# A change to a kernel

A Trainium2 kernel in raw Bass. Each change is traced through the code before it is run; then its result is given, and at the end why.

## The inputs

From the reference program:

~~~python
D_MODEL = 1024
BATCH = 1
SEQ = 512
DEPTH = 2
GRID_W = 64
CTX_LEN = 256
HEAD_DIM = 64
GROUP_W = D_MODEL // 4
N_HEADS = GROUP_W // HEAD_DIM
N_KV_HEADS = N_HEADS // 2
GQ = N_HEADS // N_KV_HEADS
KV_W = N_KV_HEADS * HEAD_DIM
IN_W = 5 * GROUP_W + 2 * (GROUP_W + 2 * KV_W)
SHORT_CONV = 3
CONF_CONV = 31
WINDOW = 128
Q_BLOCK = 128
N_EXPERTS = 16
EXPERT_FF = D_MODEL
CAPACITY_FACTOR = 2
ROPE_THETA = 10000.0
EPS = 1e-6
DEPTH_2 = 1
GDN_HEADS = 4
GDN_HEAD_DIM = 128
GDN_WIDTH = GDN_HEADS * GDN_HEAD_DIM
CONV_WIDTH = 4
CHUNK = 64
SWA_HEADS = 8
SWA_HEAD_DIM = 64
SWA_WIDTH = SWA_HEADS * SWA_HEAD_DIM
DILATED_CONFIGS = ((128, 1), (512, 4), (2048, 16))
BAND_BLOCK = 128
MIX_WIDTH = GDN_WIDTH + SWA_WIDTH
IN_SIZES = (3 * GDN_WIDTH, GDN_WIDTH, GDN_HEADS, GDN_HEADS, SWA_WIDTH, SWA_WIDTH, SWA_WIDTH)
IN_COLS = sum(IN_SIZES)
IN_SPLITS = tuple(int(c) for c in np.cumsum(IN_SIZES)[:-1])
D_FF = 2816
FFN_CONV_WIDTH = 3
RMS_EPS = 1e-6
L2_EPS = 1e-6
def setup_inputs(seed=0):
    out = dict(first_inputs(seed))
    for name, value in second_inputs(seed + 1).items():
        if name != "x":
            out[name + "_2"] = value
    return out
def setup_inputs(seed=0):
    import zlib
    import numpy as np
    out = dict(_drawn_inputs(seed))
    spreads = {}
    factors = {'ada_b': 2.932,
     'norm1_g': 6.313,
     'norm2_g': 6.537,
     'conv_b_b': 64.0,
     'conv_ln_g': 200.0,
     'conv_ln_b': 200.0,
     'sink': 8.0,
     'q_norm_g': 57.565,
     'k_norm_g': 179.969,
     'final_g': 4.461,
     'ln1_2': 3.564,
     'gdn_norm_2': 6.349,
     'ln2_2': 11.122,
     'ln_f_2': 21.485}
    for name, (base, spread) in spreads.items():
        noise = np.random.default_rng([zlib.crc32(name.encode()), seed]).standard_normal(out[name].shape)
        drawn = base * np.exp(spread * noise) if base else spread * noise
        out[name] = __import__('jax').numpy.asarray(drawn.astype(out[name].dtype))
    for name, factor in factors.items():
        out[name] = (out[name] * factor).astype(out[name].dtype)
    return out
~~~

## The kernel

This version passes the check below. Parts that the changes do not touch are left out, as marked.

~~~python
import numpy as np
import concourse.bass as bass
from concourse import mybir
from contextlib import ExitStack
F32 = mybir.dt.float32
F32R = mybir.dt.float32r
U32 = mybir.dt.uint32
ALU = mybir.AluOpType
ACT = mybir.ActivationFunctionType
AX = mybir.AxisListType
D = 1024
NRING = 3
# ... lines 13 to 17 left out
EPS = 1e-6
V_C, V_CC = 0, 8
V_L = 16
V_ADA, V_N1, V_N2, V_CA, V_CB, V_CBB, V_LG, V_LB, V_LN = 0, 48, 56, 64, 70, 132, 134, 136, 138
V_LN1, V_LN2, V_CQ, V_FC = V_L + 2 * V_LN, V_L + 2 * V_LN + 8, V_L + 2 * V_LN + 16, V_L + 2 * V_LN + 64
NVEC = V_FC + 66
R_GDN, R_SINK, R_QK = 0, 128, 136
NROW = R_QK + 768
C_ID, C_ONE, C_MP, C_MN, C_IOTA, C_ROPE, C_LEV, C_CAU = 0, 128, 256, 384, 512, 576, 1088, 1984
# ... lines 27 to 30 left out
        self.sem, self.n, self.at, self.sure = sem, 0, {}, False
# ... lines 32 to 49 left out
class Ring:
    def __init__(self, slots, freed):
        self.slots, self.freed, self.i = slots, freed, -1
    def take(self, *free):
        self.i += 1
        k, before = self.slots[self.i % len(self.slots)], {}
        for b in k:
            for done, name in self.freed.get(b, ()):
                before[done] = max(before.get(done, 0), done[name])
            self.freed[b] = free
        return k, [(done.sem, n) for done, n in before.items()]
# ... lines 61 to 68 left out
def weight_steps():
# ... lines 70 to 75 left out
        for k0, nj, c0, cw in halves:
# ... lines 77 to 90 left out
    def ada(l, units):
        for u in units:
            add("ada_w", (l,), 0, 8, u * 512, 512, "raw")
# ... lines 94 to 105 left out
        for half in (0, 512):
# ... lines 107 to 132 left out
    for half in (0, 512):
        for k0 in (512, 0) if half == 0 else (0, 512):
# ... lines 135 to 139 left out
        for half in (0, 512):
# ... lines 141 to 143 left out
    for st in steps[mix:mix + LOOK + 1]:
# ... lines 145 to 158 left out
        for st in ld["steps"]:
# ... lines 160 to 166 left out
    next(ld for ld in loads if ld["slot"] == NRING)["rows"] = True
    next(ld for ld in loads if ld["slot"] == NRING and ld["lead"][0])["sums"] = True
    next(ld for ld in loads[third:] if ld["slot"] == NRING)["scratch"] = True
    ahead, done = [], 0
    for used in range(len(steps)):
        now = []
# ... lines 173 to 184 left out
def span(m, t):
    if t >= 4:
        return 0, 0
    return (max(0, t - 1), min(4, t + 2)) if m == 0 else (0, 4)
def groups(m, t, h):
    b0, b1 = span(m, t)
    return (2 * (b1 - b0 + 2) + 3) // 4
def attention_plan(l, need_ctx):
    T = 6
# ... lines 194 to 221 stand in the diff
                yield
            plan.append(("scale", s))
            yield
        plan.append(("sigmoid",))
        yield
        for s in parts:
            plan.append(("gate", s))
            yield
        while len(keys) < T:
            yield
# ... lines 232 to 302 stand in the diff
    pieces = [(s, None) for s in parts]
    pieces += [(s, (j, i)) for j in range(31) if j != 15 for s in parts for i in range(2)]
    return pieces, 5 * len(parts) - (1 if need_ctx else 0)
def experts_plan(need_ctx):
    T = 6 if need_ctx else 4
    plan, late, work = [], [], []
# ... lines 309 to 360 left out
        for half in range(2):
# ... lines 362 to 375 left out
        for _ in range((2, 0)[q] if need_ctx else (0, 2)[q]):
# ... lines 377 to 421 left out
    plan = []
    later = [("col", n, c) for n in ("qb", "kb") for c in range(4)] + [("tok", n, k) for n in ("vb", "z") for k in (0, 2, 4, 6)]
    units = (4, 5, 6, 7, 0, 1, 2, 3)
# ... lines 425 to 475 left out
def program(nc, vecs, rows, frow, heads, consts, hconst, bias, x, ctxt, ada_w, w_in, w_out, router,
            w_gate, w_up, w_down, w_in2, w_out2, w_gate2, w_up2, w_down2, out):
    with ExitStack() as es:
# ... lines 479 to 482 left out
        VEC = sb("VEC", 128, NVEC)
        ROW = sb("ROW", 128, NROW)
        CON = sb("CON", 128, NCONST)
        RT_W = sb("ROUTER", 128, 2, 8, 32)
        X = sb("X", 128, 6, D)
# ... lines 488 to 494 left out
        SM = sb("SM", 128, 512)
# ... lines 496 to 507 left out
        VECY, TM0, TM1 = sb("VECY", 128, 1024)[:, :], sb("TM0", 128, 512)[:, :], sb("TM1", 128, 512)[:, :]
        PS = es.enter_context(nc.psum_tensor("PS", [128, 4096], F32))
        IDN, ONE = CON[:, C_ID:C_ID + 128], CON[:, C_ONE:C_ONE + 128]
# ... lines 511 to 519 left out
        P, A, V, G = Done(pe), Done(act), Done(dve), Done(pool)
        N_CONSTS = 16 * 3
        def ar(off, *dims):
            return shaped(AR, off, dims)
        def rf(off, *dims):
            return shaped(RF, off, dims)
# ... lines 526 to 551 left out
            return h.rearrange("p (j n) -> p j n", j=nj), lo.rearrange("p (j n) -> p j n", j=nj)
        where = {}
        def held(*key):
# ... lines 555 to 580 stand in the diff
        GATE1 = [ar(6144, 1024), ar(9216, 1024)]
        TMPB = [ar(7168, 512), ar(7680, 512), ar(8448, 512), ar(10240, 512)]
        SSD = SM[:, 16:52].rearrange("p (t h) -> p t h", h=6)
# ... lines 584 to 600 left out
        def streams(l):
            return ((0, 0, 4), (1, 4, 2))
# ... lines 603 to 708 left out
        def tensor(e):
            todo, freed = iter(steps), {}
            every = Ring([(i,) for i in range(8)], freed)
            def bank(ring, key, *free):
                k, before = ring.take(*free)
                for s, n in before:
                    e.wait_ge(s, n)
                where[key] = k
                return held(*key)
# ... lines 718 to 733 left out
            def ada(ring, l, u, q):
                if q == 3:
                    o = bank(ring, ("adat", l, u), (V, ("mods", l, u)))
                    e.wait_ge(act, A["adarow", l, u])
                    for c in range(4):
                        ins = e.matmul(o[:, 2 * c:2 * c + 2], ROW4[:, 128 * c:128 * c + 128], SEL[:, 0:2], start=True, stop=True)
                    ins.then_inc(pe, P(("adat", l, u)))
                    return
                if q == 0:
                    bank(ring, ("ada", l, u), (A, ("adarow", l, u)))
                o = held("ada", l, u)
                st, w, _ = weights()
                for i in range(4):
                    ins = e.matmul(o[32 * i:32 * i + 32, :], S32[:, st["k0"] + i, :], w[:, i, :], start=q == 0, stop=q == 1)
                ins.then_inc(pe, P(("w", st["i"]), ("adaq", l, u, q)))
# ... lines 749 to 765 left out
            def project(l, need_ctx):
                parts = [(0, 0, 512)] + ([(1, 512, 256)] if need_ctx else [])
# ... lines 768 to 793 left out
                for m in range(2):
                    for t in range(6):
                        where["pm", l, m, t] = None
                    for _ in range(4):
                        st, h, lo = weights()
                        for t in range(6):
# ... lines 800 to 807 left out
                                ins = e.matmul(o, HTL[:, j, z], h[:, i, a0:512], start=False, stop=j == 7)
                            names = [("pm", l, m, t)] if st["k0"] == 6 else []
                            if t == 5:
# ... lines 811 to 816 stand in the diff
                o = bank(ring, ("qkT", l, m, t), (A, ("qkT", l, m, t)))
                if m:
                    e.wait_ge(pool, G["rt", l, m, t])
                else:
                    e.wait_ge(dve, V["rt", l, m, t])
                for i in range(i0, 3):
                    ins = e.transpose(o[:, 128 * i:128 * i + 128], rt[:, 128 * i:128 * i + 128], IDN)
                ins.then_inc(pe, P(("qkT", l, m, t)))
            def spread(ring, l, m, s, half, tmp):
                o = bank(ring, ("spread", l, m, s, half), (A, ("spread", l, m, s, half)))
                for c in range(4):
                    e.wait_ge(dve, V["diag", l, m, s, half, c])
# ... lines 829 to 886 stand in the diff
                        some = [(r, b) for r in range(2) for b in range(nb)][4 * g:4 * g + 4]
                        o = bank(small, ("eT", l, i, g), (A, ("eT", l, i, g)))
                        e.wait_ge(act, A["exp", l, i + some[-1][0]])
# ... lines 890 to 905 stand in the diff
                        blocks = [*range(b0, b1), 4, 5]
# ... lines 907 to 917 stand in the diff
                        for r in range(2):
                            ins = e.matmul(o[64 * r:64 * r + 64, 128:256],
                                           STATS[(i - 1 + r) % 6][:, 2:3].to_broadcast([128, 64]), IDN, start=True, stop=True)
                        ins.then_inc(pe, P(("pv", l, i)))
# ... lines 922 to 928 left out
            def route(l, need_ctx):
                T = 6 if need_ctx else 4
# ... lines 931 to 966 left out
            def experts(l, need_ctx):
                main, side = Ring([(i,) for i in range(6)], freed), Ring([(6,), (7,)], freed)
                final = Ring([(i,) for i in range(8)], freed)
                T, n_ = (6, 96) if need_ctx else (4, 64)
# ... lines 971 to 1309 left out
        def scalar(e):
# ... lines 1311 to 1326 left out
            def ada(l, u, q):
                if q < 2:
                    weights()
                elif q == 2:
                    e.wait_ge(pe, P["adaq", l, u, 1])
                    if u or l:
                        e.wait_ge(pe, P["adat", *((l, u - 1) if u else (0, 11))])
                    e.activation(ROW4, held("ada", l, u), ACT.Copy).then_inc(act, A(("adarow", l, u)))
            def preload(fn, c):
                e.activation(SM[0:1, c:c + 1], CON[0:1, C_ONE:C_ONE + 1], fn)
            def square(dst, key, t, src, c):
# ... lines 1338 to 1348 left out
            def split_hidden(l, s):
                e.wait_ge(dve, V["msc", l, 0])
                z, n = ((slice(0, 512), 512), (slice(512, 768), 256))[s]
                for j in range(8):
                    if s:
                        e.wait_ge(pe, P["hTc", l, j // 2])
                        src = held("hTc", l, j // 2)[:, 256 * (j % 2):256 * (j % 2) + 256]
                    else:
                        e.wait_ge(pe, P["hT", l, j, 0])
                        src = held("hT", l, j, 0)
# ... lines 1359 to 1363 left out
            def project(l, need_ctx):
                parts = [(0, 0, 512)] + ([(1, 512, 256)] if need_ctx else [])
# ... lines 1366 to 1373 left out
                                     ).then_inc(act, A(("pf", l, f, s)))
                    if not need_ctx and f == COLUMNS[2]:
                        split_hidden(l, 1)
# ... lines 1377 to 1387 stand in the diff
                if m == t == 0:
                    e.wait_ge(pe, P["pm", l, 1, 5])
                e.activation(QKT[m][:, i0:3, 128 * t:128 * t + 128],
                             held("qkT", l, m, t)[:, 128 * i0:384].rearrange("p (a b) -> p a b", b=128), ACT.Copy
                             ).then_inc(act, A(("qkT", l, m, t)))
            def spread(l, m, s, half, dst, *before):
                e.wait_ge(pe, P["spread", l, m, s, half, 3])
                for sm, n in before:
                    e.wait_ge(sm, n)
                e.activation(dst[:, 512 * half:512 * half + 512], held("spread", l, m, s, half), ACT.Copy
                             ).then_inc(act, A(("spread", l, m, s, half)))
            def attend(l, need_ctx):
# ... lines 1400 to 1438 stand in the diff
                        for j in range(2):
                            e.activation(YHI[j][:, z], YT[:, j, z], ACT.Copy).then_inc(act, A(("yhi", l, j)))
                    elif what == "spread" and k[0] == 2:
                        _, s, half = k
                        spread(l, 2, s, half, GATE1[s], (dve, V["gated", l, 1 if need_ctx else 0, 1]))
                    elif what == "exp":
                        i, m, t, h = k
# ... lines 1446 to 1452 stand in the diff
                            e.wait_ge(pe, P["pv", l, i - 6 + (i + 1) % 2])
                        e.activation(eb[:, 0:wl + 256], score(l, i, wl)[2], ACT.Exp, bias=st[:, 1:2],
                                     scale=0.125, accum_out=st[:, 2:3]).then_inc(act, A(("exp", l, i)))
                        if m == 0:
# ... lines 1457 to 1471 stand in the diff
                        n1 = 128 * min(4, 2 * nb - 4 * g)
                        e.wait_ge(pe, P["eT", l, i, g])
                        if i > 2:
                            e.wait_ge(pe, P["pv", l, i - 3])
                        e.activation(ETP[i // 2 % 2][:, 512 * g:512 * g + n1], held("eT", l, i, g)[:, 0:n1], ACT.Copy
                                     ).then_inc(act, A(("eT", l, i, g)))
# ... lines 1478 to 1487 left out
            def mix_out(l):
                z = slice(0, 512 if l else 768)
                e.wait_ge(dve, V["attended", l])
                for j in range(2, 8):
                    src = YT[:, j, z] if j < 4 else YT2[:, j - 4, z]
# ... lines 1493 to 1498 left out
            def route(l, need_ctx):
                T = 6 if need_ctx else 4
# ... lines 1501 to 1511 left out
            def experts(l, need_ctx):
                T, n_ = (6, 96) if need_ctx else (4, 64)
# ... lines 1514 to 1816 left out
        def vector(e):
# ... lines 1818 to 1827 left out
            def ada(l, u, q):
                if q < 2:
                    weights()
                    return
                if q < 4:
                    return
                qv = V_L + l * V_LN + V_ADA + 4 * u
                m_ = MODS2[:, l, 4 * u:4 * u + 4, :]
                e.wait_ge(pe, P["adat", l, u])
                b4 = held("adat", l, u)[:, 0:8].rearrange("p (c s) -> p c s", s=2)
                e.tensor_tensor(m_, b4, VEC[:, qv:qv + 4].unsqueeze(2).to_broadcast([128, 4, 2]), ALU.add
                                ).then_inc(dve, V(("mods", l, u)))
                for i, (s, n) in enumerate(((1, V_N1), (4, V_N2))):
                    if u == 2 * s + 1:
                        g = VEC[:, V_L + l * V_LN + n:V_L + l * V_LN + n + 8].unsqueeze(2).to_broadcast([128, 8, 2])
                        e.wait_ge(dve, V.n)
                        e.scalar_tensor_tensor(MSC2[:, l, i, :, :], MODS2[:, l, 8 * s:8 * s + 8, :], 1.0, g, ALU.add,
                                               ALU.mult).then_inc(dve, V(("msc", l, i)))
# ... lines 1846 to 1878 left out
            def project(l, need_ctx):
                parts = [(0, 0, 512)] + ([(1, 512, 256)] if need_ctx else [])
                vb = V_L + l * V_LN
                pieces, each = conv_plan(need_ctx)
                taps = {}
                def convolve_some():
                    for s, tap in pieces[:each]:
                        t0, n = ((0, 512), (512, 256))[s]
                        if tap is None:
                            e.wait_ge(dve, V["glu", l, 1, s])
                            for i in range(2):
                                w = vb + V_CB + 30 + i
                                e.tensor_scalar(YT[:, 2 + i, t0:t0 + n], UB[:, i, t0:t0 + n], VEC[:, w:w + 1],
                                                VEC[:, vb + V_CBB + i:vb + V_CBB + i + 1], ALU.mult, ALU.add
                                                ).then_inc(dve, V())
                                taps[s, i] = V.n
                        else:
                            j, i = tap
                            d, w = j - 15, vb + V_CB + 2 * j + i
                            lo, hi = max(0, -d), min(n, n - d)
                            y = YT[:, 2 + i, t0 + lo:t0 + hi]
                            e.wait_ge(dve, taps[s, i])
                            e.scalar_tensor_tensor(y, UB[:, i, t0 + lo + d:t0 + hi + d], VEC[:, w:w + 1], y, ALU.mult, ALU.add
                                                   ).then_inc(dve, V(*([("conv", l, s)] if (j, i) == (30, 1) else [])))
                            taps[s, i] = V.n
                    del pieces[:each]
# ... lines 1905 to 1921 left out
                for i in range(2):
                    for s, t0, n in parts:
# ... lines 1924 to 1926 left out
                        e.tensor_scalar(y[:, t0:t0 + n], u_[:, t0:t0 + n], w1, None, ALU.mult).then_inc(dve, V())
# ... lines 1928 to 1933 left out
                        e.wait_ge(dve, V.n)
                        e.tensor_tensor(y[:, t0:t0 + n], y[:, t0:t0 + n], AB[:, i, t0:t0 + n], ALU.mult
                                        ).then_inc(dve, V(("conva", l, i, s)))
# ... lines 1937 to 1946 stand in the diff
                rt = RTC[t]
                src = QKV[:, t, 512 * m + 64 * h0:512 * m + 384]
                sv = src.rearrange("p (h d) -> p h d", d=64)
                if half == 0:
                    e.wait_ge(act, A["qkv", l, m, 5])
# ... lines 1952 to 1972 left out
                else:
# ... lines 1974 to 1977 left out
                    e.tensor_copy(rt[:, 256:384], QKV[:, t, 512 * m + 256:512 * m + 384]).then_inc(dve, V(("rt", l, m, t)))
            def spread(l, m, s, half, tmp, *before):
                for c in range(4):
                    j = 4 * half + c
                    if half or s:
                        e.wait_ge(pe, P["spread", l, m, *((s, 0) if half else (0, 1)), c])
                    for sm, n in before:
                        e.wait_ge(sm, n)
                    e.tensor_scalar(tmp[c], IDN, MODS2[:, l, 8 * m + j, s:s + 1], None, ALU.mult
                                    ).then_inc(dve, V(("diag", l, m, s, half, c)))
# ... lines 1988 to 2024 stand in the diff
                        e.wait_ge(act, A["std", l])
                        e.reciprocal(CH[:, 0, z], CH[:, 0, z]).then_inc(dve, V())
                    elif what == "scale":
                        s, = k
                        z = (slice(0, 512), slice(512, 768))[s]
                        for i in range(2):
                            y = YT[:, 2 + i, z]
# ... lines 2032 to 2047 stand in the diff
                            e.wait_ge(act, A["yhi", l, j])
                            e.tensor_tensor(YLO[j][:, z], YT[:, j, z], YHI[j][:, z].bitcast(F32), ALU.subtract
                                            ).then_inc(dve, V(("ylo", l, j)))
                    elif what == "spread" and k[0] == 0:
                        spread(l, 2, *k[1:], [TM0[:, 128 * c:128 * c + 128] for c in range(4)])
                    elif what == "rowmax":
                        i, m, t, h = k
                        b0, b1 = span(m, t)
                        wl = 128 * (b1 - b0)
# ... lines 2057 to 2065 left out
                        if i > 5:
                            e.wait_ge(act, A["exp", l, i - 6])
                        e.tensor_reduce(st[:, 0:1], sc, AX.X, ALU.max).then_inc(dve, V())
                        e.wait_ge(dve, V.n)
                        if m == 0:
                            e.tensor_scalar(st[:, 1:2], st[:, 0:1], -0.125, NS[:, h:h + 1], ALU.mult, ALU.min
                                            ).then_inc(dve, V(("neg", l, i)))
                        else:
                            e.tensor_scalar(st[:, 1:2], st[:, 0:1], -0.125, None, ALU.mult).then_inc(dve, V(("neg", l, i)))
                    elif what == "sum":
                        i, m, t, h = k
# ... lines 2077 to 2083 stand in the diff
                        e.reciprocal(st[:, 2:3], st[:, 2:3]).then_inc(dve, V(("sum", l, i)))
                    elif what == "part":
                        i, m, t, h = k
                        o = held("pv", l, i)
                        e.wait_ge(act, A["pv", l, i])
                        e.tensor_tensor(YT2[:, 2 * m + h % 2, 128 * t:128 * t + 128], o[:, 0:128], SHARE[i // 2 % 2],
                                        ALU.mult).then_inc(dve, V(("pv", l, i)))
                V.at["attended", l] = V.n
            def mix_out(l, need_ctx):
                nt, n_tmp = (6 if need_ctx else 4), 0
                for j in range(2, 8):
                    src = YT[:, j, 0:128 * nt] if j < 4 else YT2[:, j - 4, 0:128 * nt]
# ... lines 2096 to 2120 left out
            def route(l, need_ctx):
                T = 6 if need_ctx else 4
# ... lines 2123 to 2132 left out
                    e.tensor_copy(PARTS[:, 512:768], held("parts", l, 1)[:, 0:256]).then_inc(dve, V(("parts", l, 1)))
# ... lines 2134 to 2210 left out
                            e.tensor_copy(IDX[0:64, 1:2], o[0:64, 48:49]).then_inc(dve, V(("index", l, g)))
# ... lines 2212 to 2446 left out
                        e.tensor_tensor(os_, os_, Z[:, t, :], ALU.mult).then_inc(dve, V(("gated", t)))
# ... lines 2448 to 2597 left out
                e.tensor_copy(rt[:, 256:384], QKV[:, t, 768:896]).then_inc(pool, G(("rt", l, 1, t)))
# ... lines 2599 to 2793 left out
~~~

## The check

Each version is built for the chip and then run in the instruction-level simulator with its race detector on. The run must end, and the outputs must be finite and agree with the reference within bounds. A version can fail by a data race, a semaphore race, a deadlock, NaN or inf, wrong values, a read of memory that it has not written, or a refusal by the build. The simulator fills memory that was never written with NaN and refuses most reads of bytes that still belong to an earlier tile.

## Change 1, to the kernel above

~~~diff
--- before.py
+++ after.py
@@ -194,28 +194,29 @@
     items = [(m, t, h) for m in range(2) for t in range(T if need_ctx else 4) for h in (0, 2, 1, 3)]
     parts = [0, 1] if need_ctx else [0]
     units = [(0, u) for u in range(4, 12)] + [(1, u) for u in range(12)] if need_ctx else []
-    plan, keys, now = [], [], [0]
-    def free_bank():
-        while need_ctx and not now[0]:
+    plan, keys, between = [], [], []
+    def background():
+        if need_ctx:
+            plan.append(("squares", 0))
             yield
-    def background():
-        for t in (0, 2, 4):
-            plan.append(("squares", t))
+            for s in parts:
+                between.append([("mean", s), ("centre", s)])
+                while between:
+                    yield
+            plan.extend([("square",), ("squares", 2)])
             yield
-        plan.append(("rms",))
-        yield
+            for s in parts:
+                between.append([("var", s), ("variance", s)])
+                while between:
+                    yield
+            plan.append(("squares", 4))
+            yield
+            plan.append(("rms",))
+            yield
         plan.append(("inverse",))
         for t in range(T):
             plan.append(("turn", t))
         yield
-        for what, after in (("mean", "centre"), ("var", "variance")):
-            for s in parts:
-                yield from free_bank()
-                plan.append((what, s))
-                plan.append((after, s))
-                yield
-            plan.append(("square" if what == "mean" else "std",))
-            yield
         for s in parts:
             for i in range(2 - s):
                 plan.append(("invert", s, i))
@@ -232,71 +233,55 @@
         for s in parts:
             for half in range(2):
                 plan.append(("spread", 0, s, half))
-                yield
-                yield from free_bank()
-                plan.append(("spread", 1, s, half))
-                plan.append(("spread", 2, s, half))
-        yield
+                between.append([("spread", 1, s, half), ("spread", 2, s, half)])
+                while between:
+                    yield
         plan.append(("halve",))
     later = background()
     pairs = len(items) // 2
     nd = next(i for i, it in enumerate(items) if it[0] == 1) // 2
     for n in range(pairs + 2):
         i = 2 * n
-        now[0] = 0
         if 0 < n <= len(units):
             plan.append(("ada", *units[n - 1], 2))
         if n < pairs:
             plan.append(("head", i, *items[i]))
-        if need_ctx:
-            if 0 < n <= pairs:
-                plan += [("sum", i - 2, *items[i - 2]), ("sum", i - 1, *items[i - 1]), ("flip", i - 2, *items[i - 2])]
-            if 0 < n <= len(units):
-                plan.append(("ada", *units[n - 1], 3))
-            if n < pairs:
-                plan += [("rowmax", i, *items[i]), ("exp", i, *items[i])]
-            if 0 < n <= len(units):
-                plan.append(("ada", *units[n - 1], 4))
-            if n < pairs:
-                plan += [("rowmax", i + 1, *items[i + 1]), ("exp", i + 1, *items[i + 1])]
-            next(later, None)
-            if 0 < n <= pairs:
-                plan.append(("flip", i - 1, *items[i - 1]))
-            if n > 1:
-                plan += [("values", i - 3, *items[i - 3]), ("part", i - 3, *items[i - 3])]
-            if n < len(units):
-                plan += [("ada", *units[n], 0), ("ada", *units[n], 1)]
-            now[0] = 1
-            if nd - T <= n < nd:
-                plan.append(("keys", len(keys)))
-                keys.append(n)
-        else:
-            if n < pairs:
-                plan.append(("rowmax", i, *items[i]))
-            if 0 < n <= pairs:
-                plan += [("flips", i - 2, *items[i - 2], g) for g in range(2)]
-            for _ in range(2):
-                if nd - 3 <= n < nd:
-                    plan.append(("keys", len(keys)))
-                    keys.append(n)
-            if n < pairs:
-                plan.append(("exp", i, *items[i]))
-            if n > 1:
-                plan.append(("values", i - 3, *items[i - 3]))
-            if n < pairs:
-                plan.append(("rowmax", i + 1, *items[i + 1]))
-            if 0 < n <= pairs:
-                plan += [("sum", i - 2 + r, *items[i - 2 + r]) for r in range(2)]
-            next(later, None)
-            if n < pairs:
-                plan.append(("exp", i + 1, *items[i + 1]))
-            if n > 1:
-                plan.append(("part", i - 3, *items[i - 3]))
-            if 0 < n <= pairs and groups(*items[i - 2]) > 2:
-                plan.append(("flips", i - 2, *items[i - 2], 2))
+        if n < pairs:
+            plan.append(("rowmax", i, *items[i]))
+        if 0 < n <= pairs:
+            plan.append(("flips", i - 2, *items[i - 2], 0))
+        if 0 < n <= len(units):
+            plan.append(("ada", *units[n - 1], 3))
+        if 0 < n <= pairs and groups(*items[i - 2]) > 1:
+            plan.append(("flips", i - 2, *items[i - 2], 1))
+        if 0 < n <= len(units):
+            plan.append(("ada", *units[n - 1], 4))
+        if nd - 3 <= n < nd:
+            plan += [("keys", 2 * (n - nd + 3) + r) for r in range(2)]
+            keys += [n, n]
+        elif between:
+            plan += between.pop(0)
+        if n < pairs:
+            plan.append(("exp", i, *items[i]))
+        if n > 1:
+            plan.append(("values", i - 3, *items[i - 3]))
+        if n < pairs:
+            plan.append(("rowmax", i + 1, *items[i + 1]))
+        if n < len(units):
+            plan += [("ada", *units[n], 0), ("ada", *units[n], 1)]
+        if 0 < n <= pairs:
+            plan += [("sum", i - 2 + r, *items[i - 2 + r]) for r in range(2)]
+        next(later, None)
+        if n < pairs:
+            plan.append(("exp", i + 1, *items[i + 1]))
+        if n > 1:
+            plan.append(("part", i - 3, *items[i - 3]))
+        if 0 < n <= pairs and groups(*items[i - 2]) > 2:
+            plan.append(("flips", i - 2, *items[i - 2], 2))
         next(later, None)
     for _ in later:
-        pass
+        while between:
+            plan += between.pop(0)
     return plan
 def conv_plan(need_ctx):
     parts = (0, 1) if need_ctx else (0,)
@@ -555,26 +540,29 @@
             k = where.get(key, (0,))
             return PS[:, 512 * k[0]:512 * k[-1] + 512]
         def score(l, i, wl):
-            if l == 0 or i % 2 == 0:
-                o = held("score", l, i if l == 0 else i // 2)
+            o = held("score", l, i // 2)
+            if i % 2 == 0:
                 return o[:, 512 - wl:512], o[:, 512:768], o[:, 512 - wl:768]
-            o = held("score", l, i // 2)
+            if wl == 0:
+                return None, o[:, 1024:1280], o[:, 1024:1280]
             return o[:, 1024:1024 + wl], o[:, 768:1024], o[:, 768:1024 + wl]
         def blocks_of(l, i, m, t):
             b0, b1 = span(m, t)
             own = [*range(b0, b1)]
-            return [4, 5, *own] if l and i % 2 else [*own, 4, 5]
+            return [4, 5, *own] if i % 2 else [*own, 4, 5]
         HTH, HTL = rr(0, 8, 768), rr(6144, 8, 768)
         HN = QKV = ar(0, 6, 1024)
         HF = [VECY[:, 0:512], VECY[:, 512:1024]]
         AB, CH, UB, SG = ar(6144, 2, 768), ar(7680, 2, 768), ar(9216, 2, 768), ar(10752, 2, 768)
         YT, YT2 = ar(12288, 4, 768), rf(0, 4, 768)
-        EB, ETB = [rf(3072, 768), rf(3840, 768), VECY[:, 0:768]], [rf(o, 768) for o in (4608, 5376, 10752, 11520)]
+        EB = [rf(3072, 768), rf(3840, 768), VECY[:, 0:768]]
         QKT = [rf(6144, 3, 768), rf(8448, 3, 768)]
         YHI = [asp(10752 + 768 * j, 768) for j in range(2)] + [rr(3072 + 768 * j, 768) for j in range(6)]
         YLO = [asp(12288 + 768 * j, 768) for j in range(4)] + [rr(768 * j, 768) for j in range(4)]
         T1, T2, RTB = ar(6144, 384), ar(6528, 384), [ar(6912, 384), ar(7296, 384)]
-        RTC = [*RTB, ar(8448, 384), ar(8832, 384), ar(10752, 384), ar(11136, 384)]
+        RTC = [*RTB, ar(8448, 384), ar(8832, 384), ar(9216, 384), ar(9600, 384)]
+        SQS = [ar(9984, 384), ar(10368, 384)]
+        HALF = SM[:, 60:64]
         RTD = [*RTB, *(ar(9216 + 384 * i, 384) for i in range(4))]
         ETP = [rf(4608, 1536), rf(10752, 1536)]
         ROW4 = TM1
@@ -811,6 +799,18 @@
                                 ins.then_inc(pe, P(("w", st["i"]), *names))
                             elif names:
                                 ins.then_inc(pe, P(*names))
+                        if m and not need_ctx and st["k0"] in (2, 4):
+                            moment(every, "mean" if st["k0"] == 2 else "var", l, 0)
+            def moment(ring, what, l, s):
+                n, t0 = (512, 0) if s == 0 else (256, 512)
+                o = bank(ring, (what, l, s), (V, (what, l, s)))[:, 0:n]
+                if what == "mean":
+                    e.wait_ge(dve, V["conv", l, s])
+                else:
+                    e.wait_ge(act, A["square", l, s, 1])
+                src = YT[:, 2:4, :] if what == "mean" else SG
+                e.matmul(o, ONE, src[:, 0, t0:t0 + n], start=True, stop=False)
+                e.matmul(o, ONE, src[:, 1, t0:t0 + n], start=False, stop=True).then_inc(pe, P((what, l, s)))
             def turn_keys(ring, l, m, t, need_ctx):
                 i0 = 0 if (t < 4 or need_ctx) else 2
                 rt = RTD[t] if m else RTC[t]
@@ -829,58 +829,40 @@
                     e.matmul(o[:, 128 * c:128 * c + 128], ONE, tmp[c], start=True, stop=True
                              ).then_inc(pe, P(("spread", l, m, s, half, c)))
             def attend(l, need_ctx):
-                scores = Ring([(0, 1), (2, 3)] if l == 0 else [(0, 1, 2), (3, 4, 5)], freed)
-                turns = Ring([(4, 5)], freed)
-                small = Ring([(6,)] if l == 0 else [(6,), (7,)], freed)
-                ada_bank = Ring([(7,)], freed)
+                scores = Ring([(0, 1, 2), (3, 4, 5)], freed)
+                small = Ring([(6,), (7,)], freed)
                 for t in range(6):
                     turn_keys(every, l, 0, t, need_ctx)
                 for what, *k in plans[l][0]:
                     if what == "ada":
                         ll, u, q = k
                         if q < 2 or q == 3:
-                            ada(ada_bank, ll, u, q)
+                            ada(small, ll, u, q)
                     elif what == "keys":
                         turn_keys(small, l, 1, *k, need_ctx)
                     elif what == "mean" or what == "var":
-                        s, = k
-                        n, t0 = (512, 0) if s == 0 else (256, 512)
-                        o = bank(small, (what, l, s), (V, (what, l, s)))[:, 0:n]
-                        if what == "mean":
-                            e.wait_ge(dve, V["conv", l, s])
-                        else:
-                            e.wait_ge(act, A["square", l, s, 1])
-                        src = YT[:, 2:4, :] if what == "mean" else SG
-                        e.matmul(o, ONE, src[:, 0, t0:t0 + n], start=True, stop=False)
-                        e.matmul(o, ONE, src[:, 1, t0:t0 + n], start=False, stop=True).then_inc(pe, P((what, l, s)))
+                        moment(small, what, l, *k)
                     elif what == "spread" and k[0] == 1:
                         spread(small, l, 2, *k[1:], [TM0[:, 128 * c:128 * c + 128] for c in range(4)])
                     elif what == "head":
                         i, m, t, h = k
                         b0, b1 = span(m, t)
                         wl = 128 * (b1 - b0)
-                        if l == 0:
-                            for r in range(2):
-                                bank(scores, ("score", l, i + r), (A, ("exp", l, i + r)))
-                        else:
-                            bank(scores, ("score", l, i // 2), (A, ("exp", l, i + 1)))
+                        bank(scores, ("score", l, i // 2), (A, ("exp", l, i + 1)))
                         e.wait_ge(act, A["qkT", l, m, 5])
-                        for r, own in ((0, 1), (1, 1), (0, 0), (1, 0)) if l == 0 else ((1, 0), (0, 1), (1, 1), (0, 0)):
+                        for r, own in ((1, 0), (0, 1), (1, 1), (0, 0)):
                             rs = slice(64 * r, 64 * r + 64)
                             q = QKT[m][rs, h, 128 * t:128 * t + 128]
                             mine, ctx, _ = score(l, i + r, wl)
                             if not own:
-                                if l and r == 0:
+                                if r == 0 and wl:
                                     e.wait_ge(pe, P["ctx", l, i + 1])
                                 ins = e.matmul(ctx, q, QKT[m][rs, 2, 512:768], start=True, stop=True)
-                                if l == 0:
-                                    ins.then_inc(pe, P(("score", l, i + r)))
-                                elif r:
+                                if r:
                                     ins.then_inc(pe, P(("ctx", l, i + 1)))
                             elif wl:
                                 ins = e.matmul(mine, q, QKT[m][rs, 2, 128 * b0:128 * b1], start=True, stop=True)
-                        if l:
-                            ins.then_inc(pe, P(("score", l, i), ("score", l, i + 1)))
+                        ins.then_inc(pe, P(("score", l, i), ("score", l, i + 1)))
                     elif what == "flips":
                         i, m, t, h, g = k
                         nb = len(blocks_of(l, i, m, t))
@@ -890,16 +872,6 @@
                         for n, (r, b) in enumerate(some):
                             ins = e.transpose(o[:, 128 * n:128 * n + 128], EB[(i + r) % 3][:, 128 * b:128 * b + 128], IDN)
                         ins.then_inc(pe, P(("eT", l, i, g)))
-                    elif what == "flip":
-                        i, m, t, h = k
-                        b0, b1 = span(m, t)
-                        nb = b1 - b0 + 2
-                        o = bank(turns, ("eT", l, i), (A, ("eT", l, i)))
-                        e.wait_ge(act, A["exp", l, i])
-                        eb = EB[i % 3]
-                        for b in range(nb):
-                            ins = e.transpose(o[:, 128 * b:128 * b + 128], eb[:, 128 * b:128 * b + 128], IDN)
-                        ins.then_inc(pe, P(("eT", l, i)))
                     elif what == "values":
                         i, m, t, h = k
                         b0, b1 = span(m, t)
@@ -907,11 +879,10 @@
                         at = [blocks_of(l, i - 1 + r, m, t) for r in range(2)]
                         v0 = 512 * m + 384
                         o = bank(small, ("pv", l, i), (V, ("pv", l, i)))
-                        e.wait_ge(act, A["eT", l, i] if l == 0 else A["eT", l, i - 1, groups(m, t, h) - 1])
+                        e.wait_ge(act, A["eT", l, i - 1, groups(m, t, h) - 1])
                         for n, b in enumerate(blocks):
                             for r in range(2):
-                                c = 768 * r if l == 0 else r * 128 * len(blocks)
-                                c += 128 * at[r].index(b)
+                                c = 128 * (r * len(blocks) + at[r].index(b))
                                 ins = e.matmul(o[64 * r:64 * r + 64, 0:128], QKV[:, b, v0 + 64 * r:v0 + 64 * r + 64],
                                                ETP[i // 2 % 2][:, c:c + 128], start=n == 0, stop=n == len(blocks) - 1)
                         e.wait_ge(dve, V["sum", l, i])
@@ -1377,11 +1348,38 @@
                 for m in range(2):
                     for q in range(4):
                         weights()
+                        if m and q == 2 and not need_ctx:
+                            square_conv(l, need_ctx)
                     for t in range(6):
                         a0 = 0 if (t < 4 or need_ctx) else 256
                         e.wait_ge(pe, P["pm", l, m, t])
                         e.activation(QKV[:, t, 512 * m + a0:512 * m + 512], held("pm", l, m, t)[:, a0:512], ACT.Copy
                                      ).then_inc(act, A(("qkv", l, m, t)))
+                        if m and t and not need_ctx:
+                            square_heads(l, t - 1, need_ctx)
+                if not need_ctx:
+                    square_heads(l, 5, need_ctx)
+            def square_heads(l, t, need_ctx):
+                h0 = 0 if (t < 4 or need_ctx) else 4
+                if t < 2:
+                    e.wait_ge(dve, V["conv", l, 1 if need_ctx else 0])
+                else:
+                    e.wait_ge(dve, V["dsum", l, t - 2])
+                e.wait_ge(act, A["qkv", l, 1, t])
+                e.activation(SQS[t % 2][:, 64 * h0:384], QKV[:, t, 512 + 64 * h0:896], ACT.Square
+                             ).then_inc(act, A(("dsq", l, t)))
+            def square_conv(l, need_ctx):
+                for s, t0, n in streams(l)[:2 if need_ctx else 1]:
+                    z = slice(128 * t0, 128 * (t0 + n))
+                    e.wait_ge(dve, V["mean", l, s])
+                    for i in range(2):
+                        e.activation(SG[:, i, z], YT[:, 2 + i, z], ACT.Square).then_inc(act, A(("square", l, s, i)))
+            def roots(l, need_ctx):
+                z = slice(0, 768 if need_ctx else 512)
+                e.wait_ge(dve, V["var", l, 1 if need_ctx else 0])
+                e.activation(CH[:, 0, z], CH[:, 0, z], ACT.Sqrt).then_inc(act, A(("std", l)))
+                e.wait_ge(dve, V["dms", l])
+                e.activation(SM[:, 16:52], SM[:, 16:52], ACT.Sqrt).then_inc(act, A(("drms", l)))
             def turn_keys(l, m, t, need_ctx):
                 i0 = 0 if (t < 4 or need_ctx) else 2
                 e.wait_ge(pe, P["qkT", l, m, t])
@@ -1400,39 +1398,25 @@
                 last_flip = {}
                 for t in range(6):
                     turn_keys(l, 0, t, need_ctx)
+                if not need_ctx:
+                    roots(l, need_ctx)
                 for what, *k in plans[l][0]:
                     if what == "ada":
                         ada(*k)
                     elif what == "squares":
                         for t in (k[0], k[0] + 1):
-                            h0 = 0 if (t < 4 or need_ctx) else 4
-                            rt = RTB[t % 2]
-                            if t < 2:
-                                e.wait_ge(pe, P["qkT", l, 0, 5])
-                            else:
-                                e.wait_ge(dve, V["dsum", l, t - 2])
-                            e.activation(rt[:, 64 * h0:384], QKV[:, t, 512 + 64 * h0:896], ACT.Square
-                                         ).then_inc(act, A(("dsq", l, t)))
+                            square_heads(l, t, need_ctx)
                     elif what == "rms":
-                        e.wait_ge(dve, V["dms", l])
-                        e.activation(SM[:, 16:52], SM[:, 16:52], ACT.Sqrt).then_inc(act, A(("drms", l)))
+                        roots(l, need_ctx)
                     elif what == "keys":
                         turn_keys(l, 1, *k, need_ctx)
                     elif what == "square":
-                        for s, t0, n in streams(l)[:2 if need_ctx else 1]:
-                            z = slice(128 * t0, 128 * (t0 + n))
-                            e.wait_ge(dve, V["mean", l, s])
-                            for i in range(2):
-                                e.activation(SG[:, i, z], YT[:, 2 + i, z], ACT.Square).then_inc(act, A(("square", l, s, i)))
-                    elif what == "std":
-                        z = slice(0, 768 if need_ctx else 512)
-                        e.wait_ge(dve, V["var", l, 1 if need_ctx else 0])
-                        e.activation(CH[:, 0, z], CH[:, 0, z], ACT.Sqrt).then_inc(act, A(("std", l)))
+                        square_conv(l, need_ctx)
                     elif what == "sigmoid":
                         z = slice(0, 768 if need_ctx else 512)
                         e.wait_ge(dve, V["scaled", l, 1 if need_ctx else 0, 1])
                         for i in range(2):
-                            e.activation(SG[:, i, z], YT[:, 2 + i, z], ACT.Sigmoid).then_inc(act, A(("sig", l, i)))
+                            e.activation(SG[:, i, z], YT[:, 2 + i, z], ACT.Tanh).then_inc(act, A(("tanh", l, i)))
                     elif what == "halve":
                         z = slice(0, 768 if need_ctx else 512)
                         e.wait_ge(dve, V["gated", l, 1 if need_ctx else 0, 1])
@@ -1446,7 +1430,7 @@
                         b0, b1 = span(m, t)
                         wl = 128 * (b1 - b0)
                         st, eb = STATS[i % 6], EB[i % 3]
-                        e.wait_ge(dve, V["neg", l, i + 1 if l and i % 2 == 0 else i])
+                        e.wait_ge(dve, V["neg", l, i + 1 - i % 2])
                         if i > 2:
                             e.wait_ge(pe, P[last_flip[l, i - 3]])
                         if i > 5:
@@ -1457,15 +1441,6 @@
                             sk = R_SINK + 4 * l + h
                             e.activation(st[:, 3:4], ROW[:, sk:sk + 1], ACT.Exp, bias=st[:, 1:2]
                                          ).then_inc(act, A(("sink", l, i)))
-                    elif what == "flip":
-                        i, m, t, h = k
-                        b0, b1 = span(m, t)
-                        n1 = 128 * (b1 - b0 + 2)
-                        e.wait_ge(pe, P["eT", l, i])
-                        if i > 3:
-                            e.wait_ge(pe, P["pv", l, i - 4 + (i + 1) % 2])
-                        e.activation(ETB[i % 4][:, 0:n1], held("eT", l, i)[:, 0:n1], ACT.Copy).then_inc(act, A(("eT", l, i)))
-                        last_flip[l, i] = ("eT", l, i)
                     elif what == "flips":
                         i, m, t, h, g = k
                         nb = len(blocks_of(l, i, m, t))
@@ -1937,10 +1912,41 @@
                 for n in range(8):
                     weights()
                     convolve_some()
+                    if n == 5 and not need_ctx:
+                        convolve_some()
                     for t in (2 * n - 10, 2 * n - 9) if n > 4 else ():
                         turn_half(l, 0, t, 0, need_ctx)
                         turn_half(l, 0, t, 1, need_ctx)
+                    if n == 6 and not need_ctx:
+                        centre(l, 0)
                 assert not pieces
+                if not need_ctx:
+                    variance(l, 0)
+                    sum_heads(l, range(6), need_ctx)
+                    mean_heads(l, need_ctx)
+            def sum_heads(l, tiles, need_ctx):
+                for t in tiles:
+                    h0 = 0 if (t < 4 or need_ctx) else 4
+                    e.wait_ge(act, A["dsq", l, t])
+                    e.tensor_reduce(SSD[:, t, h0:6], SQS[t % 2][:, 64 * h0:384].rearrange("p (h d) -> p h d", d=64),
+                                    AX.X, ALU.add).then_inc(dve, V(("dsum", l, t)))
+            def mean_heads(l, need_ctx):
+                if not need_ctx:
+                    e.memset(SSD[:, 4:6, 0:4], 1.0).then_inc(dve, V())
+                e.wait_ge(dve, V.n)
+                e.tensor_scalar(SM[:, 16:52], SM[:, 16:52], 1.0 / 64, EPS, ALU.mult, ALU.add).then_inc(dve, V(("dms", l)))
+            def centre(l, s):
+                t0, n = ((0, 512), (512, 256))[s]
+                e.wait_ge(pe, P["mean", l, s])
+                for i in range(2):
+                    y = YT[:, 2 + i, t0:t0 + n]
+                    e.scalar_tensor_tensor(y, held("mean", l, s)[:, 0:n], -1.0 / 256, y, ALU.mult, ALU.add
+                                           ).then_inc(dve, V(*([("mean", l, s)] if i else [])))
+            def variance(l, s):
+                z, n = ((slice(0, 512), 512), (slice(512, 768), 256))[s]
+                e.wait_ge(pe, P["var", l, s])
+                e.tensor_scalar(CH[:, 0, z], held("var", l, s)[:, 0:n], 1.0 / 256, EPS, ALU.mult, ALU.add
+                                ).then_inc(dve, V(("var", l, s)))
             def turn_half(l, m, t, half, need_ctx):
                 h0 = 0 if (t < 4 or need_ctx) else 4
                 nh = 6 - h0
@@ -1988,37 +1994,22 @@
             def attend(l, need_ctx):
                 vb = V_L + l * V_LN
                 e.tensor_scalar(NS, ROW[:, R_SINK + 4 * l:R_SINK + 4 * l + 4], -1.0, None, ALU.mult).then_inc(dve, V(("ns", l)))
+                for i, v in enumerate((V_LG, V_LB)):
+                    e.tensor_scalar(HALF[:, 2 * i:2 * i + 2], VEC[:, vb + v:vb + v + 2], 0.5, None, ALU.mult).then_inc(dve, V())
                 for what, *k in plans[l][0]:
                     if what == "ada":
                         ada(*k)
                     elif what == "squares":
-                        for t in (k[0], k[0] + 1):
-                            h0 = 0 if (t < 4 or need_ctx) else 4
-                            e.wait_ge(act, A["dsq", l, t])
-                            e.tensor_reduce(SSD[:, t, h0:6], RTB[t % 2][:, 64 * h0:384].rearrange("p (h d) -> p h d", d=64),
-                                            AX.X, ALU.add).then_inc(dve, V(("dsum", l, t)))
+                        sum_heads(l, (k[0], k[0] + 1), need_ctx)
                     elif what == "rms":
-                        if not need_ctx:
-                            e.memset(SSD[:, 4:6, 0:4], 1.0).then_inc(dve, V())
-                        e.wait_ge(dve, V.n)
-                        e.tensor_scalar(SM[:, 16:52], SM[:, 16:52], 1.0 / 64, EPS, ALU.mult, ALU.add).then_inc(dve, V(("dms", l)))
+                        mean_heads(l, need_ctx)
                     elif what == "inverse":
                         e.wait_ge(act, A["drms", l])
                         e.reciprocal(SM[:, 16:52], SM[:, 16:52]).then_inc(dve, V(("rinv", l)))
                     elif what == "centre":
-                        s, = k
-                        t0, n = ((0, 512), (512, 256))[s]
-                        e.wait_ge(pe, P["mean", l, s])
-                        for i in range(2):
-                            y = YT[:, 2 + i, t0:t0 + n]
-                            e.scalar_tensor_tensor(y, held("mean", l, s)[:, 0:n], -1.0 / 256, y, ALU.mult, ALU.add
-                                                   ).then_inc(dve, V(*([("mean", l, s)] if i else [])))
+                        centre(l, *k)
                     elif what == "variance":
-                        s, = k
-                        z, n = ((slice(0, 512), 512), (slice(512, 768), 256))[s]
-                        e.wait_ge(pe, P["var", l, s])
-                        e.tensor_scalar(CH[:, 0, z], held("var", l, s)[:, 0:n], 1.0 / 256, EPS, ALU.mult, ALU.add
-                                        ).then_inc(dve, V(("var", l, s)))
+                        variance(l, *k)
                     elif what == "invert":
                         s, i = k
                         z = slice(512 * s + 256 * i, 512 * s + 256 * i + 256)
@@ -2032,16 +2023,15 @@
                             e.wait_ge(dve, V.n)
                             e.tensor_tensor(y, y, CH[:, 0, z], ALU.mult).then_inc(dve, V())
                             e.wait_ge(dve, V.n)
-                            e.tensor_scalar(y, y, VEC[:, vb + V_LG + i:vb + V_LG + i + 1],
-                                            VEC[:, vb + V_LB + i:vb + V_LB + i + 1], ALU.mult, ALU.add
+                            e.tensor_scalar(y, y, HALF[:, i:i + 1], HALF[:, 2 + i:3 + i], ALU.mult, ALU.add
                                             ).then_inc(dve, V(("scaled", l, s, i)))
                     elif what == "gate":
                         s, = k
                         z = (slice(0, 512), slice(512, 768))[s]
                         for i in range(2):
                             y = YT[:, 2 + i, z]
-                            e.wait_ge(act, A["sig", l, i])
-                            e.tensor_tensor(y, y, SG[:, i, z], ALU.mult).then_inc(dve, V(("gated", l, s, i)))
+                            e.wait_ge(act, A["tanh", l, i])
+                            e.scalar_tensor_tensor(y, SG[:, i, z], 1.0, y, ALU.add, ALU.mult).then_inc(dve, V(("gated", l, s, i)))
                     elif what == "halve":
                         z = slice(0, 768 if need_ctx else 512)
                         for j in range(2):
@@ -2077,7 +2067,7 @@
                         st = STATS[i % 6]
                         if m == 0:
                             e.wait_ge(act, A["sink", l, i])
-                            e.tensor_tensor(st[:, 2:3], st[:, 2:3], st[:, 3:4], ALU.add).then_inc(dve, V())
+                            e.tensor_scalar(st[:, 2:3], st[:, 2:3], st[:, 3:4], None, ALU.add).then_inc(dve, V())
                             e.wait_ge(dve, V.n)
                         else:
                             e.wait_ge(act, A["exp", l, i])
~~~

### Trace

1. The diff in order.
 - `attention_plan`: one schedule for both layers. A `between` list carries mean/var/spread work. For the last layer the mean, var and squares work leaves the plan.
 - `score`, `blocks_of`: layer 0 adopts paired scores over three banks, with a `None` case for `wl == 0`.
 - `ETB` goes. `RTC[4:6]` moves from ar 10752/11136 to 9216/9600. `SQS` is new at ar 9984/10368, and `HALF` is SM columns 60:64.
 - Tensor: `moment` is called from `project` when `need_ctx` is false. Rings become scores (0,1,2),(3,4,5) and small (6),(7); `ada` uses small; `flip` goes.
 - Scalar: `square_heads`, `square_conv`, `roots`; Sigmoid becomes Tanh; `exp` waits on `i + 1 - i % 2`.
 - Vector: `sum_heads`, `mean_heads`, `centre`, `variance`; halved scale and bias; a new gate; the sink sum as `tensor_scalar`.

2. Plan, layer 0: 48 items, 24 pairs, `nd` = 12, 20 units. At n=0 the two `next(later)` calls add squares 0 and queue mean 0. At n=1 mean 0 and centre 0 are popped and mean 1 is queued; n=2 pops it and adds square and squares 2; n=3 and n=4 pop the var entries. Squares 4 and rms come at n=4, inverse and the turns at n=5. Keys run at n=9..11 with indices 0..5, after the turns. When the loop ends, `while between: plan += between.pop(0)` drains the rest. The tensor, scalar, vector and Pool engines walk one list.

3. Can the small ring deadlock? Takes in a middle trip are flips 0, adat, flips 1, a between entry, values, ada, then flips 2 if present. Suppose ada takes slot a and flips 2 slot b; the next flips 0 takes a and waits for `adarow`. The scalar engine does that at `ada ... 2`, the first entry of the trip, needing only `adaq ... 1`, already issued, and the previous `adat`. The between entry reuses adat's slot and waits for `mods`, which the vector engine does at `ada ... 4`, earlier in the list. Flips 2 after values and ada reuses the pv slot and waits for `part`, listed just before. Two `keys` in a row wait for `qkT` copies at the same place. Every awaited release precedes the waiting take, so no cycle forms.

4. `exp i` waits for `neg` of i+1 when i is even, although `rowmax i+1` is listed later. Do the vector entries between need `exp i`? They are `ada 4`, `centre`, `variance` or spread, `rowmax i+1`; their matmuls need flips copies listed before `exp i`. No. That wait also keeps ScalarE from reading shared bank 1 while VectorE reads it, a pair the Trainium skill's PSUM page calls a collision.

5. Scores at `wl` = 512: r=1 context at 768:1024 (bank 1), r=0 own at 0:512 (bank 0), r=1 own at 1024:1536 (bank 2), r=0 context at 512:768 (bank 1) behind `P["ctx", l, i + 1]`. The two row tiles meet in bank 1 only across that wait. At `wl` = 0, new in this layout: r=1 at 1024:1280 (bank 2), r=0 at 512:768 (bank 1), with no wait needed. The last `ins` is the r=0 context matmul and carries both score names. `span` gives (0,0) for t of 4 and 5, `groups` gives 1, and `flips 1` is guarded. Could the `None` be sliced in `rowmax`? The masking lines are left out; the printed uses take index 1 or 2 or sit under `elif wl`.

6. Blocks: even items hold own then context, odd items context then own, as `blocks_of` says for both layers. `c = 128 * (r * len(blocks) + at[r].index(b))` tops at 11·128, inside the 1536 columns of `ETP`. Flips of item j wait for `pv j-3`; that is the pair two earlier, the same ETP slot, its values issued a trip before. `EB` has three slots: `exp i+1` reuses item i-2's, whose six blocks at most lie in groups 0 and 1, both listed earlier.

7. `RTC[4:6]` at 9216:9984 lie on `UB[0]`. Are taps still reading? With context, 122 pieces at 9 a call; the last `convolve_some` is at n=7, ahead of the turns of tiles 4 and 5 on the vector queue, where `turn_half` waits for `V.n` before it writes `rt`, and `assert not pieces` bounds it. `SQS` at 9984:10752 lies on `UB[1]`; `square_heads` for t<2 waits for `V["conv", ...]`, given by tap (30,1) of the last stream, the final piece. Later tiles wait for `dsum t-2`.

8. The old square's wait on `P["qkT", l, 0, 5]` is removed. Could Pool overwrite `RTB` or 9216, now shared by `RTC[4:6]` and `RTD[2:4]`, while transposes read? In layer 0 squares follow the six scalar `turn_keys`, each waiting for its transpose; in layer 1 `roots` follows them. So `drms`, then `rinv`, come after every read. The Pool wait itself is left out. `RTD[4:6]` share `SQS`, but `rinv` also follows every `dsum`.

9. Last layer in `project`: 61 pieces at 5 a call. The mean matmul sits after k0 = 2, q=1 of m=1, trip n=5. The extra call at n=5 leaves conv done there, or at latest by n=6 ahead of `centre`. The scalar engine squares after its q=2 weights, waiting for `mean`; the var matmul follows k0 = 4. ScalarE's q=3 weights come after that, and `centre` needs none of them. Banks: m=1 tiles take six of eight; mean and var take the two last held by m=0 tiles 4 and 5, whose copies ScalarE issues before. No cycle appears.

10. `SG` receives squares in `project`: its old overlay by `RTC[4:6]` is gone, and the glu use precedes conv. `variance` writes CH[:,0,0:512] at 7680:8192, below `RTC[2]` at 8448. `sum_heads` runs after the last turns; ScalarE tile 2 waits for `dsum 0`, reached once `variance` has passed.

11. Arithmetic: y' = (g·y+b)/2 by `HALF[:, i]` and `HALF[:, 2 + i]`; (tanh(y')+1)·y' equals z·sigmoid(z) for z = 2y'. `HALF` is written at the start of `attend`, and a `wait_ge(dve, V.n)` stands before its reader. Tanh over `SG` follows `scaled`, hence `std`, hence the var matmul. Columns 60:64 of SM miss `SSD` at 16:52; other users of SM are left out. The sink sum takes a [128,1] fp32 scalar, legal on VectorE.

12. Forecast: no printed line yields a fault. The riskiest new access is `SQS` and `RTC[4:6]` over `UB`, closed by `V["conv", l, ...]` and the wait for `V.n` in `turn_half`. What remains open includes the left-out masking, the left-out Pool wait and the other SM columns. A pass is expected.

Verdict before the run: it passes the check (chance of passing: 80 in 100).

### Result

The version passed the check.

## Why change 1 passed

A near version deadlocked:

~~~text
DeadlockException: Deadlock detected!
simulate(): machine quiescent with 20 timeline(s) still parked — deadlock:
  core 0 I-111: parked on SemWait { wait: SyncWait { sync_type: semaphore, id: 100, ant_name: Some("pe_done"), wait_mode: sem_ge_imm, wait_value: Some(79), wait_reg: None }, receive_overhead_ns: 0 }
  core 0 I-14075: parked on SemWait { wait: SyncWait { sync_type: semaphore, id: 102, ant_name: Some("dve_done"), wait_mode: sem_ge_imm, wait_value: Some(251), wait_reg: None }, receive_overhead_ns: 8 }
[cut]
~~~

From that version to this one:

~~~diff
--- before.py
+++ after.py
@@ -255,4 +255,6 @@
         if 0 < n <= pairs and groups(*items[i - 2]) > 1:
             plan.append(("flips", i - 2, *items[i - 2], 1))
+        if 0 < n <= len(units):
+            plan.append(("ada", *units[n - 1], 4))
         if nd - 3 <= n < nd:
             plan += [("keys", 2 * (n - nd + 3) + r) for r in range(2)]
@@ -262,6 +264,4 @@
         if n < pairs:
             plan.append(("exp", i, *items[i]))
-        if 0 < n <= len(units):
-            plan.append(("ada", *units[n - 1], 4))
         if n > 1:
             plan.append(("values", i - 3, *items[i - 3]))
~~~

The easiest place to break was small ring reuse after `adat`. In layer 0 at n=1 the takes on `small` up to `mean` are `flips` 0, `ada` 3 (`adat`), `flips` 1 (item 0 has `groups` 2), then `mean`. `ada` 0 of the n=0 trip took bank 6, so these take 7, 6, 7, 6. `mean` therefore waits for the release written in `bank(ring, ("adat", l, u), (V, ("mods", l, u)))`.

Vector gives `mods` at `ada` 4. In this version that entry stands before `plan += between.pop(0)`, so Vector releases the bank before `centre` waits for `P["mean", l, s]`.

In the near version `ada` 4 stood after `exp`, hence after the `between` entries. TensorE would wait for `mods` before issuing `mean`, while Vector sat in `centre` waiting for `mean`, with `mods` behind it on its own queue. The message shows a wait on `pe_done` (79) beside one on `dve_done` (251); the message names no engine or key and is cut, so it does not identify them.

The rule comes from the code: on each in-order queue, a release must be listed before any wait that depends on the take it frees. The simulator pass settles nothing about the chip; not run there.

The trace in hindsight. The forecast was right. Step 3 decided it: the `between` entry "waits for `mods`, which the vector engine does at `ada ... 4`, earlier in the list", exactly what the near version lacked.

Step 3 also has a false phrase: "Two `keys` in a row wait for `qkT` copies". At n=9..11 the flipped items are at t of 4, 4 and 5, with `groups` 1, so there is no `flips` 1. The first key takes the `flips` 0 bank and waits for `eT`; the second takes the `adat` bank and waits for `mods`. No cycle follows. Step 4 wrongly counts spread among the Vector entries between the two `rowmax`: the `between` spreads are 1 and 2, and Vector acts only on `spread` with `k[0] == 0`. Its conclusion stands.

Steps 8, 9 and 11 rest partly on left-out lines: the Pool wait, earlier convolution calls and `pm` bank takes, and other SM columns. Step 5 leaves the masking open. The pass settles these for the simulator only.

To carry over. When a schedule change puts several kinds of work on one two-bank ring, list the takes in order and check that each bank's release stands, on its engine's queue, before any wait on the work that reuses that bank.
